# A change to a kernel

A Trainium2 kernel in Tile for eight cores. Each change is traced through the code before it is run; then its result is given, and at the end why.

## The inputs

From the reference program:

~~~python
D_MODEL = 1024
BATCH = 1
SEQ = 512
DEPTH = 2
GRID_W = 64
CTX_LEN = 256
EPS = 1e-6
F_FLOOR = 1e-20
N_MOD = 6
HG_WIDTH = 512
HG_HEADS = 4
HG_DIM = HG_WIDTH // HG_HEADS
CHUNK = 16
SC_WIDTH = 512
SC_HALF = SC_WIDTH // 2
CONV_W = 3
IN_COLS = 5 * HG_WIDTH + 3 * SC_WIDTH
SPLITS = tuple(HG_WIDTH * i for i in range(1, 6)) + (5 * HG_WIDTH + SC_WIDTH, 5 * HG_WIDTH + 2 * SC_WIDTH)
PEER_HEADS = 8
PEER_QDIM = 256
PEER_HALF = PEER_QDIM // 2
N_KEYS = 128
N_EXPERTS = N_KEYS * N_KEYS
PEER_TOPK = 16
PEER_BLOCK = 128
kernel_name = 'hybrid_hgrn2_shortconv_peer_dit'
_drawn_inputs = setup_float32
def setup_float32(seed: int = 0) -> dict:
    key = jax.random.key(0)
    ks = jax.random.split(key, 17)
    nrm = lambda k, shape, scale: jax.random.normal(k, shape, jnp.float32) * scale
    mix_w = HG_WIDTH + SC_WIDTH
    return {
        'x': nrm(ks[0], (BATCH, SEQ, D_MODEL), 1.0),
        'c': nrm(ks[1], (BATCH, D_MODEL), 1.0),
        'ctx': nrm(ks[2], (BATCH, CTX_LEN, D_MODEL), 1.0),
        'c_ctx': nrm(ks[3], (D_MODEL,), 1.0),
        'w_mod': nrm(ks[4], (DEPTH, D_MODEL, N_MOD * D_MODEL), 0.5 * D_MODEL ** -0.5),
        'b_mod': nrm(ks[5], (DEPTH, N_MOD * D_MODEL), 0.01),
        'norm1_g': 1.0 + nrm(ks[6], (DEPTH, D_MODEL), 0.1),
        'norm2_g': 1.0 + nrm(ks[7], (DEPTH, D_MODEL), 0.1),
        'w_in': nrm(ks[8], (DEPTH, D_MODEL, IN_COLS), D_MODEL ** -0.5),
        'conv_w': nrm(ks[9], (DEPTH, CONV_W, SC_WIDTH), CONV_W ** -0.5),
        'w_out': nrm(ks[10], (DEPTH, mix_w, D_MODEL), mix_w ** -0.5),
        'lb_logits': nrm(ks[11], (DEPTH, 2, HG_WIDTH), 0.5),
        'peer_wq': nrm(ks[12], (DEPTH, D_MODEL, PEER_HEADS * PEER_QDIM), D_MODEL ** -0.5),
        'peer_subkeys': nrm(ks[13], (DEPTH, PEER_HEADS, 2, N_KEYS, PEER_HALF), PEER_HALF ** -0.5),
        'peer_u': nrm(ks[14], (DEPTH, N_EXPERTS, D_MODEL), D_MODEL ** -0.5),
        'peer_v': nrm(ks[15], (DEPTH, N_EXPERTS, D_MODEL), PEER_HEADS ** -0.5),
        'final_g': 1.0 + nrm(ks[16], (D_MODEL,), 0.1),
    }
def setup_float32(seed=0):
    import zlib
    import numpy as np
    out = dict(_drawn_inputs(seed))
    spreads = {}
    factors = {'ctx': 32.958, 'c_ctx': 21.648}
    for name, (base, spread) in spreads.items():
        noise = np.random.default_rng([zlib.crc32(name.encode()), seed]).standard_normal(out[name].shape)
        drawn = base * np.exp(spread * noise) if base else spread * noise
        out[name] = __import__('jax').numpy.asarray(drawn.astype(out[name].dtype))
    for name, factor in factors.items():
        out[name] = (out[name] * factor).astype(out[name].dtype)
    return out
def setup_inputs():
    return {k: jnp.asarray(v).astype(jnp.bfloat16) for k, v in setup_float32(0).items()}
~~~

## The kernel

This version passes the check below. Parts that the changes do not touch are left out, as marked.

~~~python
import numpy as np
from concourse import mybir
import concourse.bass as bass
BF = mybir.dt.bfloat16
F32 = mybir.dt.float32
I32 = mybir.dt.int32
A = mybir.AluOpType
AF = mybir.ActivationFunctionType
AX = mybir.AxisListType
ET = mybir.EngineType
RG = [list(range(8))]
EPS = 1e-6
# ... lines 13 to 15 left out
CT = 8
# ... lines 17 to 28 left out
def body(tc, ins, outs):
    nc = tc.nc
    V, S, G, T = nc.vector, nc.scalar, nc.gpsimd, nc.tensor
    dma = nc.sync.dma_start
    pid = nc.sync.partition_id()
    def ag(o, i, pat="R p f -> S p R f"):
        with tc.collective(replica_groups=RG, shared_outs=[o], sems=1) as cc:
            (r,) = cc.sems
            inc = cc.remote_dma_broadcast_einops(o, i, remote_sem=r, repeat=pat)
            cc.wait_inc(r, inc, acquire=[o])
    def a2a(o, i, pat="R p S f -> S p R f"):
        with tc.collective(replica_groups=RG, shared_outs=[o], sems=1) as cc:
            (r,) = cc.sems
            inc = cc.remote_dma_broadcast_einops(o, i, remote_sem=r, rearrange=pat)
            cc.wait_inc(r, inc, acquire=[o])
    def rs(o, i, pat="R p S f -> S p f"):
        with tc.collective(replica_groups=RG, shared_outs=[o], shared_ins=[i], sems=1) as cc:
            (r,) = cc.sems
            inc = cc.remote_dma_broadcast_einops(o, i, remote_sem=r, reduce=pat, op=A.add)
            cc.wait_inc(r, inc, acquire=[o], acquire_for_writing=[i])
# ... lines 49 to 64 left out
        .astype(np.float32), name="c_mat")
# ... lines 66 to 72 left out
    with tc.sbuf_pool(name="pers", bufs=1) as P, tc.psum_pool(name="psa", bufs=3) as PA, tc.psum_pool(name="psb", bufs=5) as PB:
# ... lines 74 to 84 left out
        MB = P.tile([128, 8, 20], F32, name="MB")
# ... lines 86 to 91 left out
        SF = P.tile([128, 6, 128], BF, name="SF")
        SB = P.tile([128, 6, 128], BF, name="SB")
# ... lines 94 to 96 left out
        skT = P.tile([128, 16, 128], BF, name="skT")
# ... lines 98 to 104 left out
        ik = P.tile([128, 128, CT], BF, name="ik")
# ... lines 106 to 110 left out
        WO = P.tile([128, 8, 1024], BF, name="WO")
# ... lines 112 to 132 left out
            dma(out=WC[:, :, 64:128], in_=w[:, :, bass.ds(o + 2560, 64)])
            dma(out=WC[:, :, 0:64], in_=w[:, :, bass.ds(o + 3072, 64)])
        def load_wc(l):
            w, o = win(l)
# ... lines 137 to 147 stand in the diff
            wv_ = ins["peer_wq"][l].rearrange("(k p) c -> p k c", p=128)
            for q in qs:
                dma(out=wq[:, :, 512 * q:512 * q + 512], in_=wv_[:, :, 512 * q:512 * q + 512])
        def load_v(l, q):
            pv = ins["peer_v"][l].rearrange("(j p) d -> p j d", p=128)
            dma(out=VV[:, 2 * q:2 * q + 2, :], in_=pv[:, 2 * q:2 * q + 2, :])
        def sumsq(a, b, halves=False):
            sq = P.tile([128, 8, 96], BF, name="sq", tag="sq", bufs=1)
# ... lines 156 to 164 left out
        def warm(rhs, n):
            p = psB([128, 512])
            for _ in range(n):
                T.matmul(p[:], lhsT=ident, rhs=rhs, start=True, stop=True)
# ... lines 169 to 174 left out
        SEGX, SEGC = (0, 64, 0), (64, 96, 1)
        def squares(a, b):
            sq = P.tile([128, 8, 96], BF, name="sq", tag="sq", bufs=1)
# ... lines 178 to 185 left out
        def norm_seg(l, gs, seg, after, post=None, split=False):
            norm_b(norm_a(l, gs, seg), after, post, split)
        def norm_a(l, gs, seg):
            a, b, c = seg
            sq = squares(a, b)
            xa = P.tile([128, 8, 64], F32, name="xa", tag="xa", bufs=1)
            V.tensor_tensor(out=xa[:, :, 0:b - a], in0=xT[:, :, a:b], in1=bc(mod(l, gs, c), 2, [128, 8, b - a]), op=A.mult)
            return l, gs, seg, sq, xa
        def norm_b(args, after, post=None, split=False):
# ... lines 195 to 197 left out
            rt = P.tile([128, 96], F32, name="rt", tag="rt", bufs=1)
            pow_rstd(rt[:, a:b], p[:, a:b])
            if post is not None:
                post()
            d = hc if c else hx
            for E_, k0, k1 in ([(V, 0, 4), (G, 6, 8), (V, 4, 6)] if split else [(V, 0, 4), (V, 4, 8)]):
                E_.tensor_tensor(out=xa[:, k0:k1, 0:n], in0=xa[:, k0:k1, 0:n], in1=bc(rt[:, a:b], 1, [128, k1 - k0, n]), op=A.mult)
                E_.tensor_tensor(out=d[:, k0:k1], in0=xa[:, k0:k1, 0:n], in1=bc(mod(l, gs - 1, c)[:, k0:k1], 2, [128, k1 - k0, n]), op=A.add)
            after()
        def norm2(l, gs, fill):
            rt = P.tile([128, 96], F32, name="rt", tag="rt", bufs=1)
            xa = P.tile([128, 8, 64], F32, name="xa", tag="xa", bufs=1)
            xac = P.tile([128, 8, 32], F32, name="xac", tag="xac", bufs=1)
            p = sumsq(0, 96, True)
            V.tensor_tensor(out=xa[:], in0=xT[:, :, 0:64], in1=bc(mod(l, gs, 0), 2, [128, 8, 64]), op=A.mult)
            G.tensor_tensor(out=xac[:], in0=xT[:, :, 64:96], in1=bc(mod(l, gs, 1), 2, [128, 8, 32]), op=A.mult)
            pow_rstd(rt[:], p[:])
            fill()
            G.tensor_tensor(out=xac[:], in0=xac[:], in1=bc(rt[:, 64:96], 1, [128, 8, 32]), op=A.mult)
            V.tensor_tensor(out=xa[:], in0=xa[:], in1=bc(rt[:, 0:64], 1, [128, 8, 64]), op=A.mult)
            V.tensor_tensor(out=hq[:, :, 0:64], in0=xa[:], in1=bc(mod(l, gs - 1, 0), 2, [128, 8, 64]), op=A.add)
            G.tensor_tensor(out=hq[:, :, 64:96], in0=xac[:], in1=bc(mod(l, gs - 1, 1), 2, [128, 8, 32]), op=A.add)
            S.activation(hx[:], hq[:, :, 0:64], AF.Copy)
            S.activation(hc[:], hq[:, :, 64:96], AF.Copy)
            ag_x(True)
        def HXk(k):
            return HXs[k // 4][:, :, k % 4, :]
        def ag_x(with_c=False):
# ... lines 226 to 228 left out
            with tc.collective(replica_groups=RG, shared_outs=[o for o, _ in parts], sems=len(parts)) as cc:
                sems = cc.sems
                incs = [cc.remote_dma_broadcast_einops(o.rearrange("p r k t -> p r (k t)"), i.rearrange("p k t -> p (k t)"),
                                                       remote_sem=sm, repeat="R p f -> S p R f") for sm, (o, i) in zip(sems, parts)]
                for sm, inc, (o, _) in zip(sems, incs, parts):
                    cc.wait_inc(sm, inc, acquire=[o])
        def ag_c(mid=lambda: None):
            o, i = HC[:].rearrange("p r k t -> p r (k t)"), hc[:].rearrange("p k t -> p (k t)")
            with tc.collective(replica_groups=RG, shared_outs=[o], sems=1) as cc:
                (r,) = cc.sems
                inc = cc.remote_dma_broadcast_einops(o, i, remote_sem=r, repeat="R p f -> S p R f")
                mid()
                cc.wait_inc(r, inc, acquire=[o])
        with tc.sbuf_pool(name="pro", bufs=1) as R:
# ... lines 243 to 303 left out
            msA = R.tile([128, 4], F32, name="msA")
            V.tensor_tensor(out=msA[:].rearrange("p (g c) -> p g c", c=2), in0=pm[:], in1=bc(ng[:, 0:2], 2, [128, 2, 2]), op=A.add)
            rt0 = R.tile([128, 96], F32, name="rt0")
            xa0 = R.tile([128, 8, 96], F32, name="xa0")
            pow_rstd(rt0[:], pss[:])
            table("sigmoid_and_others")
            for (a, b, c) in (SEGX, SEGC):
                V.tensor_tensor(out=xa0[:, :, a:b], in0=xT[:, :, a:b], in1=bc(rt0[:, a:b], 1, [128, 8, b - a]), op=A.mult)
            ag(MA[:].rearrange("p (r j) c -> p r (j c)", r=8), msA[:])
            V.tensor_scalar(out=MA[:, 8:16, :], in0=MA[:, 8:16, :], scalar1=1.0, scalar2=None, op0=A.add)
            V.tensor_tensor(out=MA[:, 8:16, :], in0=MA[:, 8:16, :], in1=bc(ng[:, 2:10], 2, [128, 8, 2]), op=A.mult)
            for (a, b, c), d, fn in ((SEGX, hx, ag_x), (SEGC, hc, ag_c)):
                for E_, k0, k1 in ([(V, 0, 8)] if c else [(V, 0, 4), (G, 6, 8), (V, 4, 6)]):
                    E_.tensor_tensor(out=xa0[:, k0:k1, a:b], in0=xa0[:, k0:k1, a:b], in1=bc(mod(0, 1, c)[:, k0:k1], 2, [128, k1 - k0, b - a]), op=A.mult)
                    E_.tensor_tensor(out=d[:, k0:k1], in0=xa0[:, k0:k1, a:b], in1=bc(mod(0, 0, c)[:, k0:k1], 2, [128, k1 - k0, b - a]), op=A.add)
                fn()
                S.activation(hq[:, :, a:b], d[:], AF.Copy)
# ... lines 321 to 324 left out
            warm(hx[:].rearrange("p k t -> p (k t)"), 6)
            for t in (AD, AT, SF, SB):
# ... lines 327 to 348 left out
            def mods_ag():
                msB = P.tile([128, 20], F32, name="msB")
                V.tensor_tensor(out=msB[:].rearrange("p (g c) -> p g c", c=2), in0=mb[0][:], in1=bc(ng[:, 18:28], 2, [128, 10, 2]), op=A.add)
                return msB
            def mods_b2():
                G.tensor_copy(MD0[:].rearrange("p (r j) c -> p r (j c)", r=8), MB[:, :, 0:8])
                G.tensor_copy(MD1[:].rearrange("p (r j) c -> p r (j c)", r=8), MB[:, :, 8:20])
                for t, i, n in ((MD0, 2, 28), (MD1, 1, 10), (MD1, 4, 36)):
                    m_ = t[:, 8 * i:8 * i + 8, :]
                    G.tensor_scalar(out=m_, in0=m_, scalar1=1.0, scalar2=None, op0=A.add)
                    G.tensor_tensor(out=m_, in0=m_, in1=bc(ng[:, n:n + 8], 2, [128, 8, 2]), op=A.mult)
        def sk_t(l, q):
            pk = psB([128, 8, 128], BF)
            for i in range(8):
# ... lines 363 to 370 stand in the diff
            full = l == 0
            nl = 96 if full else 64
            xr_ = HXk
            cr_ = lambda k: HC[:, :, k, :]
            def projx(W, m, k0=0, k1=8, p=None):
                if p is None:
# ... lines 377 to 386 left out
            kf = X.tile([128, 768], F32, name="kf") if not full else None
            Q0 = X.tile([128, 768], BF, name="Q0")
            QP = X.tile([128, 768], BF, name="QP")
# ... lines 390 to 394 left out
            ST = X.tile([128, 5, 128], F32, name="ST")
            tots = {0: f}
            m = 1
            while m < 128:
# ... lines 399 to 403 left out
            ocv = X.tile([64, 8, nl], BF, name="ocv")
            cvr = X.tile([64, 8, nl], BF, name="cvr")
            cv2 = X.tile([128, 4, nl], BF, name="cv2")
            gs = X.tile([128, 4, nl], F32, name="gs")
            osb = X.tile([128, 8, nl], F32, name="osb")
            opr = X.tile([128, 8, nl], F32, name="opr")
            osum = X.tile([128, 4, nl], F32, name="osum")
            og = X.tile([128, 4, nl], F32, name="og")
            osq = X.tile([128, 4, nl], BF, name="osq")
            orc = X.tile([128, 4, nl], BF, name="orc")
            ro = X.tile([128, 4 * nl], F32, name="ro")
            gps = []
            def gate_mm(h):
                if h == 0:
                    gps.append(psA([128, 4, 96]))
                pg = gps[0]
                for k in range(8):
                    T.matmul(pg[:, h, 0:nl], lhsT=WG[:, k, 128 * h:128 * h + 128], rhs=(hq[:, k, :] if full else hx[:, k, :]), start=k == 0, stop=k == 7)
                if h == 3:
                    S.activation(gs[:], pg[:, :, 0:nl], AF.Sigmoid)
            def gate_ev():
                V.tensor_tensor(out=gs[:], in0=gps[0][:, :, 0:nl], in1=gs[:], op=A.mult)
# ... lines 426 to 428 left out
            def zgate_a(p, a, b):
                sl = slice(b - 1, a - 1 if a else None, -1)
                kd = KS if full else kf
# ... lines 432 to 462 left out
            GX, GC = (2, 6), (0, 2)
            def vx_ev(p):
                S.activation(vT[:, 256:768], p, AF.Copy)
            def vcp():
# ... lines 467 to 472 left out
            def upd(g, m, q=True, E_=None):
                E_ = E_ or (G if g == GC else V)
# ... lines 475 to 529 left out
            def vals_t(g):
                pvt = psB([128, 4, 128], BF)
                for n, p in enumerate(range(*g)):
                    T.transpose(pvt[:, n, :], vT[:, 128 * p:128 * p + 128], ident)
                S.activation(v[:, g[0]:g[1], :], pvt[:, 0:g[1] - g[0], :], AF.Copy)
            def vals_r(g):
                prx = psB([128, 4, 128])
                T.matmul(prx[:, 0:g[1] - g[0]], lhsT=J, rhs=v[:, g[0]:g[1], :], start=True, stop=True)
                S.activation(vr[:, g[0]:g[1], :], prx[:, 0:g[1] - g[0]], AF.Copy)
# ... lines 539 to 541 left out
            def cut_proj(W, m, ev, n=4):
                st_ = [None]
# ... lines 544 to 554 left out
            def ux_a():
                S.activation(bg[:, 0:512], hvs[0], AF.Copy)
            def ux_b():
# ... lines 558 to 563 left out
            def conv2x_a():
# ... lines 565 to 571 left out
            def conv2x_b():
# ... lines 573 to 602 left out
            def chain(groups, items, per, slots=None, last={}):
                bud = [0.0]
                def slot():
# ... lines 606 to 610 left out
                    while items and bud[0] > 0:
                        cost, fn = items.pop(0)
# ... lines 613 to 643 left out
                while m < 128:
                    for g in groups:
                        if m == 1 and g in first:
                            continue
# ... lines 648 to 651 left out
                        else:
                            kt_ev(list(range(*g))[:3 if g == GX else 2], 0 if g == GX else 1)
                            last.get(g, lambda: None)()
# ... lines 655 to 657 left out
                while items:
                    items.pop(0)[1]()
                assert not slots
            def ocv_mul():
                ocvx()
                if full:
                    ocvc()
            def ocv_send():
                if full:
                    msB = mods_ag()
                    with tc.collective(replica_groups=RG, shared_outs=[cvr[:], MB[:]], sems=2) as cc:
                        s1, s2 = cc.sems
                        i1 = cc.remote_dma_broadcast_einops(cvr[:], ocv[:], remote_sem=s1, rearrange="R p S f -> S p R f")
                        i2 = cc.remote_dma_broadcast_einops(MB[:], msB[:], remote_sem=s2, repeat="R p f -> S p R f")
                        cc.wait_inc(s1, i1, acquire=[cvr[:]])
                        cc.wait_inc(s2, i2, acquire=[MB[:]])
# ... lines 674 to 676 left out
                load_q(l, (0 if full else 1,))
            def kt_ev(ps_, gi):
                ps_ = list(ps_)
                pk = psB([128, 4, 128], BF)
                for n, p in enumerate(ps_):
                    T.transpose(pk[:, n, :], KS[:, 128 * p:128 * p + 128], ident)
                if gi:
                    V.tensor_copy(KT[:, ps_[0]:ps_[-1] + 1, :], pk[:, 0:len(ps_), :])
                else:
                    S.activation(KT[:, ps_[0]:ps_[-1] + 1, :], pk[:, 0:len(ps_), :], AF.Copy)
            natb = [1, 0, 5, 4, 3, 2]
            def loc_mm(ps_):
                pl = psB([128, 4, 128])
                for n, p in enumerate(ps_):
# ... lines 691 to 693 left out
            def states(plc, plx):
                tot = tots[64]
                for p in range(5):
                    pl = plc[:, p, :] if p < 2 else plx[:, p - 2, :]
                    if p == 0:
                        V.tensor_copy(ST[:, 0, :], pl)
# ... lines 700 to 719 stand in the diff
                zgate(zc, 0, 256)
                qev(qc, 0, 256)
                S.activation(cg[64:128, 512:768], qc[64:128], AF.Copy)
                wv_ = cut_proj(WV, 128, vx_ev)
                items = cut_proj(WC, 128, cx_ev) + wv_ + [(0, ux), (0.85, conv1c), (0.3, lambda: vals_t(GX)), (0.85, vcp), (0, uc), (0.3, lambda: vals_r(GX))] \
                    + [(0.5, conv2x_a), (0.15, lambda: vals_t(GC)), (0.7, conv2x_b), (0.2, lambda: vals_r(GC)), (0.4, conv2c)] \
                    + [(0.5, lambda h=h: mods_b(h)) for h in range(3)]
                def last_x():
                    mods_b(3)
                    ad_copies(lambda o, i: S.activation(o, i, AF.Copy), *GC)
                    ad_copies(V.tensor_copy, *GX)
                    ocv_mul()
                chain([GX, GC], items, 0.65, last={GX: last_x, GC: lambda: mods_b(4)})
                ocv_send()
            else:
                def zcp():
                    zgate_a(projc(WZ, 128), 0, 256)
                def zcd():
                    V.tensor_scalar(out=f[:, 0:256], in0=f[:, 0:256], scalar1=lb[:, 1:2], scalar2=lb[:, 0:1], op0=A.mult, op1=A.add)
                    V.tensor_scalar(out=f[:, 0:256], in0=f[:, 0:256], scalar1=1e-20, scalar2=None, op0=A.max)
                    for p in range(2):
                        fr = f[:, 128 * p + 127:(128 * p - 1 if p else None):-1]
                        V.tensor_tensor_scan(WS[:, p, 127::-1], fr, zs[:], 1.0, A.mult, A.add)
                    V.scalar_tensor_tensor(out=KS[:, 0:256].rearrange("p (n t) -> p n t", n=2), in0=kf[:, 0:256].rearrange("p (n t) -> p n t", n=2),
                                           scalar=lb[:, 1:2], in1=WS[:, :, 1:129], op0=A.mult, op1=A.mult)
                    V.tensor_copy(tots[64][:, 0:2], WS[:, :, 0])
                WS = X.tile([128, 2, 129], F32, name="WS")
                zs = X.tile([128, 128], F32, name="zs")
                G.memset(WS[:], 1.0)
# ... lines 749 to 760 stand in the diff
                po = psA([128, 4, 128])
                for i in range(4):
                    outs_a(i, 2, 4, po)
            if full:
                plc = loc_mm([0, 1])
                plx = loc_mm([2, 3, 4])
                po = psA([128, 4, 128])
                for i in range(4):
                    outs_a(i, 2, 4, po)
                pc_ = psA([128, 2, 128])
                for i in range(2):
                    outs_a(i, 0, 2, pc_)
            else:
                plc = loc_mm([0, 1])
            states(plc, plx)
            if not full:
                for h in range(4):
# ... lines 778 to 790 stand in the diff
            S.activation(cv2[0:64], cvv[:, :, 0, :], AF.Copy)
            if full:
                mods_b2()
                for h in range(4):
                    gate_mm(h)
            table("natural_log_exp_and_others")
            py = [psA([128, 4, 96]) for _ in range(2)]
            if full:
# ... lines 799 to 809 stand in the diff
                for k in range(4):
                    T.matmul(py[dt // 4][:, dt % 4, 0:nl], lhsT=WO[:, 4 + k, 128 * dt:128 * dt + 128], rhs=cv2[:, k, :], start=k == 0 and dt % 4 == 0, stop=False)
            warm(WO[:, 0, 0:512], 3 if full else 1)
            ov = opr[:].rearrange("p (h w) t -> p h w t", w=2)
            V.tensor_tensor(out=osum[:], in0=ov[:, :, 0, :], in1=ov[:, :, 1, :], op=A.add)
            V.tensor_tensor(out=osq[:], in0=osum[:], in1=osum[:], op=A.mult)
            pn = psB([128, 4, 96])
            T.matmul(pn[:, :, 0:nl], lhsT=on128, rhs=osq[:], start=True, stop=True)
            if full:
                gate_ev()
# ... lines 820 to 870 stand in the diff
            elif l == 0 and j in (3, 7, 9, 11):
                {3: load_wa, 7: load_wb, 9: load_wc, 11: load_w2}[j](1)
        def peer(l, X, hook, last=None):
            full = l == 0
            NT = 96 if full else 64
            nhp = 12 if full else 8
            nh = nhp // 2
            act = R1[:, 0:16 * 8 * NT].rearrange("p (j r t) -> p j r t", j=16, r=8)
            qts = {}
            for n, q in enumerate((0, 2, 1, 3)):
                pq = psA([128, 4, 96])
# ... lines 882 to 892 stand in the diff
                p = psB([128, 4, 128])
                for l4 in range(4):
                    for g in range(2):
                        i = 8 * g + 4 * xi + l4
                        T.matmul(p[64 * g:64 * g + 64, l4, :], lhsT=qts[i // 4][:, i % 4, 0:64], rhs=skT[:, i, :], start=True, stop=True)
                scs.append(p)
            if full:
                p = psB([128, 4, 128])
                for l4 in range(4):
                    for g in range(4):
                        T.matmul(p[32 * g:32 * g + 32, l4, :], lhsT=qts[g][:, l4, 64:96], rhs=skT[:, 4 * g + l4, :], start=True, stop=True, tile_position=(0, 32 * g))
                scs.append(p)
            Eb = X.tile([128, 8, 16, 32], BF, name="GS", tag="GS", bufs=1)
# ... lines 906 to 924 left out
            sel = X.tile([128, 3, NT], BF, name="sel")
            st = []
            def prep(xi):
                def fn():
                    V.scalar_tensor_tensor(out=E[:, 4 * xi:4 * xi + 4].bitcast(I32), in0=scs[xi][:].bitcast(I32), scalar=-128,
                                           in1=bc(ii[:], 1, [128, 4, 128]), op0=A.bitwise_and, op1=A.bitwise_or)
                return fn
            def top1(i0, i1):
                def fn():
                    for i in range(i0, i1):
                        V.max(VI[:, 0, i, 0:8], E[:, i, :])
                    for i in range(i0, i1):
                        V.match_replace(out=E[:, i, :], in_to_replace=VI[:, 0, i, 0:8], in_values=E[:, i, :], imm_value=-3e38)
                    for i in range(i0, i1):
                        V.max(VI[:, 0, i, 8:16], E[:, i, :])
                return fn
            for xi in range(nhp // 4):
                prep(xi)()
            for i in range(0, nhp, 2):
                st.append((1.25, top1(i, i + 2), None))
            def cands():
# ... lines 946 to 953 left out
                for (a0, a1) in ((0, 1), (1, 2), (2, 3), (3, 4), (4, 5), (5, 8), (8, 16)):
                    na, nb = a1 - a0, 16 // (a0 + 1)
                    V.tensor_tensor(out=dst[:, :, off:off + na * nb].rearrange("t h (a b) -> t h a b", b=nb),
                                    in0=bc(src[:, :, 0, a0:a1], 3, [128, n2, na, nb]),
                                    in1=bc(src[:, :, 1, 0:nb], 2, [128, n2, na, nb]), op=A.add)
# ... lines 959 to 963 left out
            def top16(src, dst, h0, h1):
                def fn():
                    for h in range(h0, h1):
                        V.max(dst[:, h, 0:8], src[:, h, :])
                    for h in range(h0, h1):
                        V.match_replace(out=TM[:, h, :], in_to_replace=dst[:, h, 0:8], in_values=src[:, h, :], imm_value=-3e38)
                    for h in range(h0, h1):
                        V.max(dst[:, h, 8:16], TM[:, h, :])
# ... lines 972 to 983 left out
            def gate2():
                V.tensor_tensor(out=EX[:], in0=EX[:], in1=MK[:], op=A.mult)
                V.tensor_tensor(out=EX[:], in0=EX[:], in1=MP[:], op=A.add)
            st.append((0.8, gate2, None))
            for h in range(0, nh, 3 if nh == 6 else 2):
                st.append((1.2, top16(EX, PBv, h, h + (3 if nh == 6 else 2)), None))
            def unpack():
# ... lines 991 to 995 left out
                V.scalar_tensor_tensor(out=GE[:], in0=KF[:], scalar=-2.0, in1=PBv[:], op0=A.mult, op1=A.add)
# ... lines 997 to 1000 left out
            def selt():
                pt = psB([128, 3, 96], BF)
                for i in range(3):
# ... lines 1004 to 1006 left out
                    if full:
# ... lines 1008 to 1010 left out
                V.tensor_copy(sel[:], pt[:, :, 0:NT])
            st.append((2.0, unpack, selt))
            GSs = {}
            chunks = [(0, 32), (32, 64), (64, 96)] if full else [(0, 32), (32, 56), (56, 64)]
            nb_ = [(b - a) // CT for a, b in chunks]
            def batch(c, s):
                t0 = chunks[c][0] + CT * s
                n = chunks[c][1] - chunks[c][0]
                ee = {}
                def now():
                    e2 = X.tile([128, 128, CT], BF, name="e2", tag="e2", bufs=2)
                    e1 = X.tile([128, 128, CT], BF, name="e1", tag="e1", bufs=2)
                    V.tensor_tensor(out=e2[:], in0=ik[:], in1=bc(sel[:, 1, t0:t0 + CT], 1, [128, 128, CT]), op=A.is_equal)
                    V.tensor_tensor(out=e1[:], in0=ik[:], in1=bc(sel[:, 0, t0:t0 + CT], 1, [128, 128, CT]), op=A.is_equal)
                    V.tensor_tensor(out=e1[:], in0=e1[:], in1=bc(sel[:, 2, t0:t0 + CT], 1, [128, 128, CT]), op=A.mult)
                    ee[0] = (e1, e2)
                def later():
                    e1, e2 = ee[0]
                    if s == 0:
                        GSs[c] = X.tile([128, 8, 16, 32], BF, name="GS", tag="GS", bufs=1)
                    gs_ = GSs[c][:].rearrange("p s i t -> p (s i t)")[:, 0:128 * n].rearrange("p (s i t) -> p s i t", s=8, i=16)
                    for w in range(CT // 4):
                        pg = psB([128, 4, 128])
                        for i in range(4):
                            t = 4 * w + i
                            T.matmul(pg[:, i, :], lhsT=e2[:, :, t], rhs=e1[:, :, t], start=True, stop=True)
                        q0 = CT * s + 4 * w
                        o = gs_[:, :, :, q0:q0 + 4].rearrange("p s i t -> p t (s i)")
                        S.activation(o, pg[:], AF.Copy)
                    if s == nb_[c] - 1:
                        if c:
                            mults(c - 1)
                        gr = X.tile([128, 8, 16, 32], BF, name="GR", tag="GR", bufs=1)
# ... lines 1044 to 1046 left out
                return (2.0, now, later)
            nch = 3
            for c in range(nch):
                for s in range(nb_[c]):
# ... lines 1051 to 1060 stand in the diff
                    budget -= cost
                    if later is not None:
                        pend.append(later)
                        if later is selt:
                            break
                return budget
            def u_m(j):
                uT = uTs.pop(j)
                pz = psA([128, 8, 64])
# ... lines 1070 to 1075 stand in the diff
                        T.matmul(pz[:], lhsT=uT[:, k, :], rhs=HC[:, :, k, :], start=k == 0, stop=k == 7)
                    S.activation(act[:, j, :, 64:96], pz[:], AF.Gelu)
            ustep = 3.6 if full else 2.7
# ... lines 1079 to 1086 stand in the diff
                elif pend:
                    pump(0)
            while len(st) > rest:
                pump(0.1, rest)
# ... lines 1091 to 1102 stand in the diff
                rs(yr.rearrange("p d t -> p (d t)"), ys.rearrange("p s d t -> p s (d t)"))
                yrs[c] = yr
            def finish(c, V=V, k0=0, k1=8):
                a, b = chunks[c]
                yr = yrs[c][:, k0:k1]
                t = P.tile([128, 8, 32], F32, name="yt", tag="yt", bufs=1)[:, k0:k1, 0:b - a]
                V.tensor_tensor(out=t, in0=yr, in1=bc(mod(l, 5, 1 if a >= 64 else 0)[:, k0:k1], 2, [128, k1 - k0, b - a]), op=A.mult)
                V.tensor_tensor(out=xT[:, k0:k1, a:b], in0=xT[:, k0:k1, a:b], in1=t, op=A.add)
            def send_half(h, ys):
                k = slice(4 * h, 4 * h + 4)
                if h == 0:
                    yrs[2] = P.tile([128, 8, 32], BF, name="YR", tag="YR", bufs=2)
                rs(yrs[2][:, k].rearrange("p d t -> p (d t)"), ys[:, :, k, :].rearrange("p s d t -> p s (d t)"))
            done = set()
            def mults(c):
                if c in done:
                    return
                done.add(c)
                a, b = chunks[c]
                gr = GSs[("r", c)]
                for q in range(4):
                    av = act[:, 4 * q:4 * q + 4, :, a:b]
                    V.tensor_tensor(out=av, in0=av, in1=gr[:, :, 4 * q:4 * q + 4, :].rearrange("p r j t -> p j r t"), op=A.mult)
            pumps = {(0, 0): 3, (0, 1): 3, (0, 2): 0, (0, 3): 3} if full else {(0, 0): 3}
            pump(3)
# ... lines 1128 to 1135 stand in the diff
                        dt = 2 * d2 + dd
                        for j in range(16):
                            T.matmul(py[:, dd], lhsT=VV[:, j, 128 * dt:128 * dt + 128], rhs=act[:, j, :, a:b], start=j == 0, stop=j == 15)
                    if d2 == 1 and (c == 1 or c and full):
                        finish(c - 1)
                        hook(c, 0)
                    S.activation(ys[:, :, 2 * d2:2 * d2 + 2, :].rearrange("p s d t -> p d s t"), py[:], AF.Copy)
# ... lines 1143 to 1147 left out
                    if full and c == 2 and d2 == 2:
                        send_half(0, ys)
                        finish(2, G, 0, 4)
                        hook(c, 9)
                    if full and c == 2 and d2 == 1:
# ... lines 1153 to 1158 stand in the diff
                    send(c, ys)
            return finish
        def load_next():
            load_sk(1)
            for j in range(3):
                load_un(1, j)
        nrm = {}
        def ctx_0(k0, k1):
            if k0 == 0:
                nrm[0] = P.tile([128, 8, 32], F32, name="xac", tag="xac", bufs=1)
            G.tensor_tensor(out=nrm[0][:, k0:k1], in0=xT[:, k0:k1, 64:96], in1=bc(mod(1, 1, 1)[:, k0:k1], 2, [128, k1 - k0, 32]), op=A.mult)
        with tc.sbuf_pool(name="mix0", bufs=1, reuse_waits="tile") as X:
            mixer(0, X, None)
        with tc.sbuf_pool(name="peer0", bufs=1, reuse_waits="tile") as X:
            def hook0(c, i):
                if c == 1 and i == 0:
                    load_next()
                if c == 2 and i == 0:
                    nrm[1] = norm_a(1, 1, SEGX)
                if c == 2 and i == 1 and 1 in nrm:
                    norm_b(nrm.pop(1), ag_x)
# ... lines 1180 to 1183 left out
        def ctx_a():
            finish0(2, G, 4, 8)
            sq = P.tile([128, 8, 96], BF, name="sq", tag="sq", bufs=1)
# ... lines 1187 to 1191 left out
            load_q(1, (0,))
        def ctx_b(early, mid):
            sq, xa = nrm[0]
            p = psB([128, 32])
            for k in range(8):
                T.matmul(p[:], lhsT=on1024, rhs=sq[:, k, 64:96], start=k == 0, stop=k == 7)
            rt = P.tile([128, 96], F32, name="rt", tag="rt", bufs=1)
            pow_rstd(rt[:, 64:96], p[:])
            early()
            table("sigmoid_and_others")
            G.tensor_tensor(out=xa[:], in0=xa[:], in1=bc(rt[:, 64:96], 1, [128, 8, 32]), op=A.mult)
            G.tensor_tensor(out=hc[:], in0=xa[:], in1=bc(mod(1, 0, 1), 2, [128, 8, 32]), op=A.add)
            ag_c(mid)
            gate(HC[0:1, 0, 0, 0:1])
            load_q(1, (2,))
        with tc.sbuf_pool(name="mix1", bufs=1, reuse_waits="tile") as X:
            mixer(1, X, (ctx_a, ctx_b))
        FIN = [(0, 32, 0), (32, 56, 32), (56, 64, 64)]
        def final_a(h):
            a, b, _ = FIN[h]
            sq = squares(a, b)
            xa = P.tile([128, 8, 64], F32, name="xa", tag="xa", bufs=1)[:, :, 0:b - a]
            V.tensor_tensor(out=xa, in0=xT[:, :, a:b], in1=bc(ng[:, 44:52], 2, [128, 8, b - a]), op=A.mult)
            return sq, xa
        def final_b(h, X, sq, xa):
            a, b, _ = FIN[h]
# ... lines 1218 to 1222 left out
        def final_c(h, ob):
# ... lines 1224 to 1226 left out
            for k0 in (0, 4):
# ... lines 1228 to 1230 left out
                pts.append(pt)
            return pts
        def final_d(h, pts):
# ... lines 1234 to 1236 left out
            for i, pt in enumerate(pts):
                o, p = ot[:, 512 * i:512 * i + 512], pt[q].rearrange("t k d -> t (k d)")
                V.tensor_copy(o, p)
        def out_dma(h):
            a, b, q0 = FIN[h]
# ... lines 1242 to 1255 stand in the diff
            def hook1(c, i):
                if i == 0:
                    fs[0] = final_a(0)
                elif i == 1:
# ... lines 1260 to 1262 left out
            finish1 = peer(1, X, hook1, last_send)
            warm(busy, 4)
# ... lines 1265 to 1267 left out
            warm(busy, 4)
            finish1(2)
            ob2 = final_b(2, F, *final_a(2))
            warm(busy, 2)
            final_d(1, p1)
            final_d(2, final_c(2, ob2()))
            ag(WO[32:72], ot12)
            out_dma(1)
            out_dma(2)
        return
~~~

## The check

Each version is built for the chip and then run in the instruction-level simulator with its race detector on. The run must end, and the outputs must be finite and agree with the reference within bounds. A version can fail by a data race, a semaphore race, a deadlock, NaN or inf, wrong values, a read of memory that it has not written, or a refusal by the build. The simulator fills memory that was never written with NaN and refuses most reads of bytes that still belong to an earlier tile. Tile gives a tile its slot at its first write; tiles of one tag take their slots in the order in which the code first writes them, while other ready work may be reordered; a deadlock over slots is found when the kernel is built.

## Change 1, to the kernel above

~~~diff
--- before.py
+++ after.py
@@ -137,11 +137,12 @@
             dma(out=WG[:], in_=w[:, :, 2048:2560])
         def load_w2(l):
             dma(out=WO[:], in_=ins["w_out"][l].rearrange("(k p) d -> p k d", p=128))
-        uns = {}
+        uns, seen = {}, set()
         def load_un(l, j):
             un = P.tile([128, 1024], BF, name="un", tag="un", bufs=3)
             dma(out=un[:], in_=ins["peer_u"][l, 128 * j:128 * j + 128, :])
             uns[(l, j)] = un
+            seen.add((l, j))
         def load_sk(l):
             dma(out=skn[:], in_=ins["peer_subkeys"][l].rearrange("h w k q -> (h w k) q").rearrange("(p n) q -> p n q", n=16))
         def load_q(l, qs):
@@ -363,8 +364,11 @@
                 T.transpose(pk[:, i, :], skn[:, 8 * q + i, :], ident)
             skp.append((q, pk))
         skp = []
-        def sk_ev():
+        def sk_ev(E_=None):
             for q, pk in skp:
+                if E_ is not None and q == 0:
+                    E_.tensor_copy(skT[:].rearrange("q h (a n) -> q n (h a)", n=16)[:, 8 * q:8 * q + 8, :], pk[:])
+                    continue
                 S.activation(skT[:].rearrange("q h (a n) -> q n (h a)", n=16)[:, 8 * q:8 * q + 8, :], pk[:], AF.Copy)
             skp.clear()
         def mixer(l, X, ctx_path):
@@ -700,20 +704,29 @@
                     else:
                         V.scalar_tensor_tensor(out=ST[:, p, :], in0=ST[:, p - 1, :], scalar=tot[:, p:p + 1], in1=pl, op0=A.mult, op1=A.add)
                     S.activation(SF[0:64, p + 1, :], ST[0:64, p, :], AF.Copy)
-                    S.activation(SB[64:128, p + 1, :], ST[64:128, p, :], AF.Copy)
+                    if p < 4:
+                        S.activation(SB[64:128, p + 1, :], ST[64:128, p, :], AF.Copy)
+                    else:
+                        V.tensor_copy(SB[64:128, p + 1, :], ST[64:128, p, :])
             def outs_a(i, base, cnt, po):
                 pfw, pbw = base + i, base + cnt - 1 - i
                 o = po[:, i, :]
                 T.matmul(o, lhsT=v[:, pfw, :], rhs=AT[:, 0, pfw, :], start=i == 0, stop=False)
                 T.matmul(o, lhsT=vr[:, pfw, :], rhs=AT[:, 1, pbw, 127::-1], start=False, stop=False)
-            def outs_b(i, base, cnt, po):
-                pfw, pbw = base + i, base + cnt - 1 - i
-                o = po[:, i, :]
-                if pfw:
-                    T.matmul(o, lhsT=SF[:, pfw, :], rhs=QP[:, 128 * pfw:128 * pfw + 128], start=False, stop=i == cnt - 1 and pbw == 0)
-                if pbw:
-                    lo, hi = 128 * pbw, 128 * pbw + 127
-                    T.matmul(o, lhsT=SB[:, pbw, :], rhs=QP[:, hi:lo - 1:-1], start=False, stop=i == cnt - 1)
+            def outs_b(base, cnt, po):
+                ops = []
+                for i in range(cnt):
+                    pfw, pbw = base + i, base + cnt - 1 - i
+                    if pfw:
+                        ops.append((pfw, i, SF[:, pfw, :], QP[:, 128 * pfw:128 * pfw + 128]))
+                    if pbw:
+                        lo, hi = 128 * pbw, 128 * pbw + 127
+                        ops.append((pbw, i, SB[:, pbw, :], QP[:, hi:lo - 1:-1]))
+                ops.sort(key=lambda o: o[0])
+                left = [sum(o[1] == i for o in ops) for i in range(cnt)]
+                for n, (_, i, st_, q) in enumerate(ops):
+                    left[i] -= 1
+                    T.matmul(po[:, i, :], lhsT=st_, rhs=q, start=False, stop=n == len(ops) - 1)
             if full:
                 zc = projc(WZ, 128)
                 qc = projc(WQ, 128)
@@ -749,12 +762,12 @@
                 G.memset(zs[:], 0.0)
                 ctx_b = ctx_path[1]
                 cx, vv = [fn for _, fn in cut_proj(WC, 128, cx_ev)], [fn for _, fn in cut_proj(WV, 128, vx_ev)]
-                slots = [cx[0:2], cx[2:3], [cx[3], lambda: ctx_b(ux_a, ux_b)], [vv[0]], vv[1:3], [vv[3], conv2x_a], [conv2x_b, lambda: vals_t(GX)],
-                         [zcp, lambda: vals_r(GX)], [vcp], [lambda: vals_t(GC)]]
+                slots = [cx[0:2], cx[2:3], [cx[3], lambda: ctx_b(ux_a, ux_b)], [vv[0]], vv[1:3], [vv[3]], [zcp], [lambda: vals_t(GX), conv2x_a],
+                         [vcp, lambda: vals_r(GX)], [conv2x_b, lambda: vals_t(GC)]]
                 chain([GX], None, 0, slots)
+                zcd()
                 ocv_mul()
                 ocv_send()
-                zcd()
                 plx = loc_mm([2, 3, 4])
                 vals_r(GC)
                 kt_ev([0, 1], 1)
@@ -778,13 +791,10 @@
                     gate_mm(h)
                 gate_ev()
             if full:
-                for i in range(2):
-                    outs_b(i, 0, 2, pc_)
+                outs_b(0, 2, pc_)
                 S.activation(osb[:, :, 64:96], pc_[:].rearrange("p i (h t) -> p (i h) t", h=4), AF.Copy)
-            for i in range(4):
-                outs_b(i, 2, 4, po)
-            S.activation(osb[:, 0:4, 0:64], po[:, 0:2].rearrange("p i (h t) -> p (i h) t", h=2), AF.Copy)
-            V.tensor_copy(osb[:, 4:8, 0:64], po[:, 2:4].rearrange("p i (h t) -> p (i h) t", h=2))
+            outs_b(2, 4, po)
+            S.activation(osb[:, :, 0:64], po[:].rearrange("p i (h t) -> p (i h) t", h=2), AF.Copy)
             a2a(opr[:], osb[:])
             cvv = cvr[:].rearrange("p (q w) t -> p q w t", w=2)
             V.tensor_copy(cv2[64:128], cvv[:, :, 1, :])
@@ -799,11 +809,13 @@
                 taps(1)
                 G.tensor_copy(ik[:], bc(ikf[:], 2, [128, 128, CT]))
                 gate(opr[0:1, 0, 0:1])
-                load_q(0, (2,))
                 for j in range(3):
                     load_un(0, j)
-                load_q(0, (1, 3))
+                load_q(0, (2,))
             else:
+                sk_t(l, 0)
+                sk_t(l, 1)
+                sk_ev(V)
                 gate(opr[0:1, 0, 0:1])
                 load_q(1, (3,))
             for dt in range(8):
@@ -820,51 +832,59 @@
             V.tensor_tensor(out=og[:], in0=osum[:], in1=gs[:], op=A.mult)
             ro3 = ro[:].rearrange("p (h t) -> p h t", h=4)
             pow_rstd(ro3, pn[:, :, 0:nl])
-            sk_t(l, 0)
-            sk_t(l, 1)
-            sk_ev()
-            warm(WO[:, 0, 0:512], 2)
+            if full:
+                sk_t(l, 0)
+                sk_t(l, 1)
+                sk_ev()
+                u_t(l, 0)
+                load_un(l, 3)
+                load_q(0, (1, 3))
+            else:
+                u_t(l, 0)
+                u_t(l, 1)
+                load_un(l, 3)
+                load_un(l, 4)
             V.tensor_tensor(out=orc[:], in0=og[:], in1=ro3, op=A.mult)
             for dt in range(8):
                 for k in range(4):
                     T.matmul(py[dt // 4][:, dt % 4, 0:nl], lhsT=WO[:, k, 128 * dt:128 * dt + 128], rhs=orc[:, k, :], start=False, stop=k == 3 and dt % 4 == 3)
             for hf in range(2):
-                t = X.tile([128, 4, nl], F32, name="gt", tag=f"gt{hf}")
+                t = X.tile([128, 4, nl], F32, name="gt", tag="gt", bufs=1)
                 for a, b, c in ((SEGX, SEGC) if full else (SEGX,)):
                     V.tensor_tensor(out=t[:, :, a:b], in0=py[hf][:, :, a:b], in1=bc(mod(l, 2, c)[:, 4 * hf:4 * hf + 4], 2, [128, 4, b - a]), op=A.mult)
                 V.tensor_tensor(out=xT[:, 4 * hf:4 * hf + 4, 0:nl], in0=xT[:, 4 * hf:4 * hf + 4, 0:nl], in1=t[:], op=A.add)
-            pre = lambda: (u_t(l, 0), u_t(l, 1))
             if full:
-                norm2(l, 4, pre)
+                norm2(l, 4, lambda: (u_t(l, 1), u_t(l, 2)))
+                u_t(l, 3)
             else:
-                norm_seg(l, 4, SEGX, ag_x, pre, True)
-            u_t(l, 2)
+                norm_seg(l, 4, SEGX, ag_x, lambda: (u_t(l, 2), u_t(l, 3)), True)
+                u_t(l, 4)
             u_release(l)
-            warm(WO[:, 0, 0:512], 3)
         uTs = {}
         def u_t(l, j):
             un = uns.pop((l, j))
             pu = psB([128, 8, 128], BF)
             for k in range(8):
                 T.transpose(pu[:, k, :], un[:, 128 * k:128 * k + 128], ident)
-            uT = P.tile([128, 8, 128], BF, name="uT", tag="uT", bufs=3)
-            if j % 3 == 2:
+            uT = P.tile([128, 8, 128], BF, name="uT", tag="uT", bufs=5)
+            if j == npre[l] - 1 or j % 3 == 2 and j >= npre[l]:
                 V.tensor_copy(uT[:], pu[:])
             else:
                 S.activation(uT[:], pu[:], AF.Copy)
             uTs[j] = uT
-            if j < 3:
+            if j < npre[l]:
                 held.append(j)
                 return
             u_loads(l, j)
         held = []
+        npre = (4, 5)
         def u_release(l):
             gate(HXs[1][0:1, 0, 0, 0:1])
             for j in held:
                 u_loads(l, j)
             held.clear()
         def u_loads(l, j):
-            if j + 3 < 16:
+            if j + 3 < 16 and (l, j + 3) not in seen:
                 load_un(l, j + 3)
             if j % 2 == 0:
                 load_v(l, j // 2)
@@ -882,11 +902,13 @@
                 for i in range(4):
                     for k in range(8):
                         T.matmul(pq[:, i, 0:NT], lhsT=wq[:, k, 512 * q + 128 * i:512 * q + 128 * i + 128], rhs=(hq[:, k, :] if full else hx[:, k, :]), start=k == 0, stop=k == 7)
-                qt = X.tile([128, 4, NT], BF, name=f"qt{q}")
+                et = "e1" if n % 2 else "e2"
+                qt = X.tile([128, 128, CT], BF, name=et, tag=et, bufs=2)
+                qt = qt[:].rearrange("p a b -> p (a b)")[:, 0:4 * NT].rearrange("p (i t) -> p i t", i=4)
                 if n % 2:
-                    V.tensor_copy(qt[:], pq[:, :, 0:NT])
+                    V.tensor_copy(qt, pq[:, :, 0:NT])
                 else:
-                    S.activation(qt[:], pq[:, :, 0:NT], AF.Copy)
+                    S.activation(qt, pq[:, :, 0:NT], AF.Copy)
                 qts[q] = qt
             scs = []
             for xi in range(2):
@@ -1051,10 +1073,16 @@
                     st.append(batch(c, s))
             rest = sum(nb_[1:])
             pend = []
+            mid = []
             def pump(budget, stop=0):
                 for fn in pend:
-                    fn()
+                    if fn is selt and full:
+                        mid.append(fn)
+                    else:
+                        fn()
                 pend.clear()
+                if mid:
+                    return budget
                 while len(st) > stop and budget > 0:
                     cost, now, later = st.pop(0)
                     now()
@@ -1070,6 +1098,8 @@
                 for k in range(8):
                     T.matmul(pz[:], lhsT=uT[:, k, :], rhs=HXk(k), start=k == 0, stop=k == 7)
                 S.activation(act[:, j, :, 0:64], pz[:], AF.Gelu)
+                while mid:
+                    mid.pop()()
                 if full:
                     pz = psA([128, 8, 32])
                     for k in range(8):
@@ -1079,8 +1109,8 @@
             acc = 0.0
             for j in range(16):
                 u_m(j)
-                if j < 13:
-                    u_t(l, j + 3)
+                if j + npre[l] < 16:
+                    u_t(l, j + npre[l])
                 acc += ustep - (0.7 if j % 3 == 1 else 0.0)
                 if len(st) > rest:
                     acc = pump(acc, rest)
@@ -1091,12 +1121,23 @@
             pump(0)
             table("natural_log_exp_and_others")
             yrs = {}
+            yss = {}
+            def new_ys(c):
+                n = chunks[c][1] - chunks[c][0]
+                ys = X.tile([128, 8, 8, 32], BF, name="YS", tag="YS", bufs=2)
+                yss[c] = ys[:].rearrange("p s d t -> p (s d t)")[:, 0:64 * n].rearrange("p (s d t) -> p s d t", s=8, d=8)
+                return yss[c]
+            def open_last():
+                new_ys(2)
+                for c in (1, 2):
+                    n = chunks[c][1] - chunks[c][0]
+                    yr = P.tile([128, 8, 32], BF, name="YR", tag="YR", bufs=2)
+                    yrs[c] = yr[:].rearrange("p d t -> p (d t)")[:, 0:8 * n].rearrange("p (d t) -> p d t", d=8)
+                last(0, [yrs[c].rearrange("p d t -> p (d t)") for c in (1, 2)], [yss[c].rearrange("p s d t -> p s (d t)") for c in (1, 2)])
             def send(c, ys):
                 n = chunks[c][1] - chunks[c][0]
-                if c == 2 and last is not None:
-                    yr = P.tile([128, 8, 32], BF, name="YR", tag="YR", bufs=2)
-                    yrs[c] = yr[:].rearrange("p d t -> p (d t)")[:, 0:8 * n].rearrange("p (d t) -> p d t", d=8)
-                    last(yrs[c].rearrange("p d t -> p (d t)"), ys.rearrange("p s d t -> p s (d t)"))
+                if last is not None and c:
+                    last(c, yrs[c].rearrange("p d t -> p (d t)"), ys.rearrange("p s d t -> p s (d t)"))
                     return
                 yr = P.tile([128, 8, 32], BF, name="YR", tag="YR", bufs=2)
                 yr = yr[:].rearrange("p d t -> p (d t)")[:, 0:8 * n].rearrange("p (d t) -> p d t", d=8)
@@ -1128,8 +1169,7 @@
             for c, (a, b) in enumerate(chunks):
                 n = b - a
                 mults(c)
-                ys = X.tile([128, 8, 8, 32], BF, name="YS", tag="YS", bufs=2)
-                ys = ys[:].rearrange("p s d t -> p (s d t)")[:, 0:64 * n].rearrange("p (s d t) -> p s d t", s=8, d=8)
+                ys = new_ys(c) if c not in yss else yss[c]
                 for d2 in range(4):
                     py = psA([128, 2, 8, n])
                     for dd in range(2):
@@ -1153,6 +1193,8 @@
                         hook(c, 1)
                     elif d2 >= 2 and (c == 1 or c and full):
                         hook(c, d2 - 1)
+                if c == 1 and last is not None:
+                    open_last()
                 if full and c == 2:
                     send_half(1, ys)
                 else:
@@ -1242,14 +1284,23 @@
             dma(out=outs[0][0].rearrange("(r t) d -> t r d", t=64)[a:b], in_=WO[q0:q0 + b - a])
         ot0 = skn[0:32].rearrange("p a b -> p (a b)")[:, 0:1024]
         ot12 = skn[32:72].rearrange("p a b -> p (a b)")[:, 0:1024]
-        def last_send(o, i):
-            with tc.collective(replica_groups=RG, shared_outs=[WO[0:32], o], shared_ins=[i], sems=2) as cc:
-                s1, s2 = cc.sems
-                i1 = cc.remote_dma_broadcast_einops(WO[0:32], ot0, remote_sem=s1, repeat="R p f -> S p R f")
-                i2 = cc.remote_dma_broadcast_einops(o, i, remote_sem=s2, reduce="R p S f -> S p f", op=A.add)
-                cc.wait_inc(s2, i2, acquire=[o], acquire_for_writing=[i])
-                cc.wait_inc(s1, i1, acquire=[WO[0:32]])
-            out_dma(0)
+        lc = {}
+        def last_send(c, o, i):
+            red = lambda o, i, sm: lc["cc"].remote_dma_broadcast_einops(o, i, remote_sem=sm, reduce="R p S f -> S p f", op=A.add)
+            if c == 0:
+                lc["cm"] = tc.collective(replica_groups=RG, shared_outs=[WO[0:32]] + o, shared_ins=i, sems=3)
+                lc["cc"] = lc["cm"].__enter__()
+                return
+            cc = lc["cc"]
+            sm = cc.sems[c]
+            inc = red(o, i, sm)
+            if c == 1:
+                lc["i"] = cc.remote_dma_broadcast_einops(WO[0:32], ot0, remote_sem=cc.sems[0], repeat="R p f -> S p R f")
+            cc.wait_inc(sm, inc, acquire=[o], acquire_for_writing=[i])
+            if c == 2:
+                cc.wait_inc(cc.sems[0], lc["i"], acquire=[WO[0:32]])
+                lc["cm"].__exit__(None, None, None)
+                out_dma(0)
         with tc.sbuf_pool(name="fin", bufs=1, reuse_waits="tile") as F, tc.sbuf_pool(name="peer1", bufs=1, reuse_waits="tile") as X:
             fs = {}
             busy = HXs[0][:, 0:2].rearrange("p r k t -> p (r k t)")
~~~

### Trace

1. The hunks, in the diff's order.
 - `seen` records the loaded `un` pairs. `sk_ev(E_)` may copy q=0 on Vector.
 - `states` writes SB[64:128, 5] on Vector. `outs_b` becomes one sorted list.
 - The layer 1 `slots` are reordered, and `zcd` moves before `ocv_mul`.
 - `osb` is evacuated by one activation. `load_q` and `load_un` are reordered.
 - Layer 1 `sk_t` moves earlier. `u_t` is called ahead 4 or 5 times (`npre`), and uT goes from 3 to 5 bufs. `gt` becomes one tag, and some `warm` calls go.
 - `qt` lives in tags e1/e2. `selt` is delayed through `mid`.
 - YS for chunk 2 and YR for chunks 1 and 2 are made in `open_last`. One collective with 3 semaphores spans both sends.

2. `sk_ev(V)`: Vector reads a bf16 PSUM tile and writes SBUF, which is legal. Both copies write skT at different heads. In layer 1 `skn` was refilled by `load_sk(1)` in `load_next`, and `ot0`, which also lives in skn, is written only in peer 1. skT's last layer 0 reads are in peer 0. Traced accesses order these.

3. `outs_b(2, 4, po)`: i=0 gives (2,SF),(5,SB); i=1 gives (3),(4); i=2 gives (4),(3); i=3 gives (5),(2). Sorted: 2,2,3,3,4,4,5,5, eight matmuls, two for each column block. Does the new order upset `has_written`? `outs_a` has start=True only for i=0, which clears the whole bank's bits; its remaining matmuls write every block. The PSUM page of the Trainium skill says that a matmul without the first flag adds where the bit is set, so the eight add in any order. stop falls on the last one, and the skill gives it no hardware effect. `outs_b(0, 2, pc_)`: (1,0,SB[1]) and (1,1,SF[1]), the same set as before. `left` is unused.

4. `states`: for p=4, Vector writes SB[64:128, 5, :] from ST[64:128, 4, :], both in SBUF at partition 64. The evacuation `po[:].rearrange("p i (h t) -> p (i h) t", h=2)` is [128,8,64], matching `osb[:, :, 0:64]`. The sum is unchanged.

5. Slots: ten lists before and ten after, so `assert not slots` sees the same count. vals_t(GX) reads vT 256:768, written by vx_ev from vv[3] in slot 6; it stands in slot 8. vals_r(GX) in slot 9 reads v[2:6] after that. vals_t(GC) in slot 10 follows vcp in slot 9. conv2x_a (8) precedes conv2x_b (10), and ocv_mul follows. `zcp` in slot 7 supplies f and kf to `zcd`, now right after the chain; tots[64] exists by then. kt_ev([0,1], 1) still follows the KS write. The conv bodies are left out; the full path already runs vcp before conv2x_a.

6. `un`, layer 0: un0..un2 fill three slots. `u_t(0,0)` transposes un0, then `load_un(0,3)` takes its slot. The fill makes u_t 1 and 2, then u_t 3. held=[0,1,2,3] at release: j=0 skips 3, which is in `seen`, and loads V 0; j=1 loads 4; j=2 loads 5 and V 1; j=3 loads 6. All earlier un are consumed. In peer, step j=0 does u_m(0) then u_t(0,4), which loads 7 and V 2. The last u_t is j=11 with 15. No pair is missing and none is loaded twice.

7. `un`, layer 1: load_next gives 0..2. After u_t 0 and 1, tiles 3 and 4 take those slots. u_t 2, 3, 4 follow. Release loads 5, 6, 7. Peer step 0 pops uT 0 and then u_t(1,5) takes its slot: five live at most, with bufs=5. Does a sync-queue load wait on something behind it? For its slot load_un(1,3) waits only on PE transposes of data already loaded, so no cycle appears.

8. `load_q(0,(1,3))` moves after load_un(0,3); peer reads q in the order 0,2,1,3, and all four are issued before peer. Space: uT adds 4096 B in pers; gt gives back 1536 B in mix0 and qt 4 x 768 B in peer0. The full total cannot be formed from the printed lines.

9. `qt` in e2,e1,e2,e1: 768 elements at most, of 1024. Two tiles of each tag fill two slots. A batch's e2 reuses the first one after the score matmuls, which are coded before any `now()`. There is no deadlock: those matmuls depend on no batch.

10. `mid`: can `while len(st) > rest: pump(0.1, rest)` spin for ever when selt lands in mid after the last u_m? With selt pended, the next pump moves it to mid and returns; the next u_m runs it before its context matmuls. The costs shown up to unpack are 7.5 for top1, a few for candidates, gate2 0.8, top16 pairs and 2.0 for unpack, against about 3.4 each trip, so selt is pended around the middle of 16 trips. A batch's now(), which reads `sel`, cannot be issued meanwhile, since pump returns on mid. The middle costs are left out, but the margin is wide.

11. The last collective. At c=1, after its four d2 groups, `open_last` makes YS for chunk 2 and YR for chunks 1 and 2, and enters with `sems=3`. YS bufs=2: chunk 2 takes chunk 0's slot, and rs(0) acquired that one for writing. YR bufs=2: chunk 0's YR was read by finish(0) at c=1, d2=1, and chunk 2's takes the slot after chunk 1's. No cycle.

12. Semaphores: c=1 uses sems[1], the WO broadcast sems[0], c=2 sems[2]. Each has one kind of increment and one wait, so no count is shared. `lc["i"]` is waited for at c=2, before `out_dma(0)`. Is ot0 written before the c=1 send? Layer 1 hooks run only for c=1, d2=1..3, and `send` follows them; the earlier version sent ot0 after the same hooks. Its writer's call is in left out lines.

13. Chunk 2's YS is named in `shared_ins` at entry but written afterwards by `S.activation(ys...)`. Could a peer read it too early? `acquire_for_writing=[i]` shows that remote parties read i. If readiness is signalled only at entry, the second reduction would race. If it is tied to each reduce call, the activations precede `red(o, i, sm)` for c=2 and are ordered. The printed lines do not show which; the Trainium skill does not say. Ordinary work inside an open collective is established by ag_c's `mid()`. Sizes: both lists carry AP views with 8*n columns, n=24 and 8, as reduce needs.

14. Weighing: PSUM groups, slots, loads and the mid queue all close. The one open place is step 13, where a race or a refusal is possible but not shown. The riskiest new access is the remote read of chunk 2's YS. The line nearest to closing it is `inc = red(o, i, sm)`, issued only after ys is complete. The forecast is a pass with moderate confidence; the alternative is a data race at that place.

Verdict before the run: it passes the check (chance of passing: 64 in 100).

### Result

The version failed with a data race.

~~~text
concourse.bass_interp.WorkerRaceCondition: Worker process crashed during simulation: 1 (exit code 1), 2 (exit code 1), 3 (exit code 1), 4 (exit code 1), 5 (exit code 1), 6 (exit code 1), 7 (exit code 1), 8 (exit code 1)
Worker 1 raised bass_rust.RaceCondition: Multi-core race on YS_4657: prior op issued by core 0, current op issued by core 4 (detected on core 0)
READ(YS_4657) without proper synchronization with prior op WRITE(YS_4657) which is core 0 Activation instruction #261, but this READ is only synchronized with core 0 Activation instructions through #260.
Prior Instruction I-4698 : ACT Activation wait:S[PE_88]>=2947 out=[dt.bfloat16@YS_4657_set:[[2048, 128], [8, 2], [64, 8], [1, 8]]] in=[dt.float32@pa_4665_set:[[128, 128], [1, 128]], 0, 1, 0] func=ActivationFunctionType.Copy  update:S[Activation_88]++1 layer=timed_kernel
Current Instruction I-4801 :  PL RemoteDMABroadcastHostgenTriggerAnt wait:S[Activation_88]>=262 out=[dt.bfloat16@YR_4659_set:[[256, 128], [1, 64]]] in=[dt.bfloat16@YS_4657_set:[[2048, 128], [1, 512]]] contiguous_bytes=128 remote_sem=107 remote_sem_name=collective_6_88 local_sem_update=SyncUpdate(sync_type='semaphore', id=129, ant_name='DMAHOSTGEN1_88', update_mode='sem-add-imm', update_value=16, update_reg=None) src_stride_d=128 src_stride_i=262144 src_stride_j=0 dst_stride_s=0 dst_stride_i=262144 dst_stride_j=0 dim_i=128 dim_j=1 dst_shared=False cce=1 cce_dtype=6 replica_group_size=8 port_pee [cut]
Prior Instruction Traceback:
File "kernel.py", line 28, in kernel
body(tc, ins, outs)
File "kernel.py", line 1314, in body
finish1 = peer(1, X, hook1, last_send)
File "kernel.py", line 1182, in peer
S.activation(ys[:, :, 2 * d2:2 * d2 + 2, :].rearrange("p s d t -> p d s t"), py[:], AF.Copy)
~~~

## Trying a fix

Step 13 of the trace found this fault, at chunk 2: `YR_4659` has 64 columns, 8*8. Core 4's pull of core 0's `YS_4657` is ordered only through core 0's Activation #260, while #261 writes that tile; the wait for 262 is on core 4's own count. A collective entered after the writes supplies the order.

~~~diff
--- before.py
+++ after.py
@@ -1134,5 +1134,4 @@
                     yr = P.tile([128, 8, 32], BF, name="YR", tag="YR", bufs=2)
                     yrs[c] = yr[:].rearrange("p d t -> p (d t)")[:, 0:8 * n].rearrange("p (d t) -> p d t", d=8)
-                last(0, [yrs[c].rearrange("p d t -> p (d t)") for c in (1, 2)], [yss[c].rearrange("p s d t -> p s (d t)") for c in (1, 2)])
             def send(c, ys):
                 n = chunks[c][1] - chunks[c][0]
@@ -1285,20 +1284,15 @@
         ot0 = skn[0:32].rearrange("p a b -> p (a b)")[:, 0:1024]
         ot12 = skn[32:72].rearrange("p a b -> p (a b)")[:, 0:1024]
-        lc = {}
         def last_send(c, o, i):
-            red = lambda o, i, sm: lc["cc"].remote_dma_broadcast_einops(o, i, remote_sem=sm, reduce="R p S f -> S p f", op=A.add)
-            if c == 0:
-                lc["cm"] = tc.collective(replica_groups=RG, shared_outs=[WO[0:32]] + o, shared_ins=i, sems=3)
-                lc["cc"] = lc["cm"].__enter__()
-                return
-            cc = lc["cc"]
-            sm = cc.sems[c]
-            inc = red(o, i, sm)
-            if c == 1:
-                lc["i"] = cc.remote_dma_broadcast_einops(WO[0:32], ot0, remote_sem=cc.sems[0], repeat="R p f -> S p R f")
-            cc.wait_inc(sm, inc, acquire=[o], acquire_for_writing=[i])
+            wo = [WO[0:32]] if c == 1 else []
+            with tc.collective(replica_groups=RG, shared_outs=wo + [o], shared_ins=[i], sems=3 - c) as cc:
+                sems = list(cc.sems)
+                inc = cc.remote_dma_broadcast_einops(o, i, remote_sem=sems[0], reduce="R p S f -> S p f", op=A.add)
+                if c == 1:
+                    i1 = cc.remote_dma_broadcast_einops(WO[0:32], ot0, remote_sem=sems[1], repeat="R p f -> S p R f")
+                cc.wait_inc(sems[0], inc, acquire=[o], acquire_for_writing=[i])
+                if c == 1:
+                    cc.wait_inc(sems[1], i1, acquire=[WO[0:32]])
             if c == 2:
-                cc.wait_inc(cc.sems[0], lc["i"], acquire=[WO[0:32]])
-                lc["cm"].__exit__(None, None, None)
                 out_dma(0)
         with tc.sbuf_pool(name="fin", bufs=1, reuse_waits="tile") as F, tc.sbuf_pool(name="peer1", bufs=1, reuse_waits="tile") as X:
~~~

Each reduction now enters its collective after its own source is complete, so the readiness that peers receive covers every Activation write of that chunk. The early WO broadcast stays with chunk 1, and three semaphores remain in all. The risk is a second fault behind the first: `ot0` written in a left-out line after the chunk 1 send, or wrong values from the reordered slots. Both seem unlikely, so a pass is expected. Chance of passing: 82 in 100.

The patched version passed the check.

The run confirms that entering a collective after chunk 2's `YS` is written removes the race; the patched version was not run on a chip. The patch cures the fault. It gives up the single entry shared by both sends and keeps chunk 1's send together with the early `WO[0:32]` broadcast. It also leaves `open_last` making the tiles, which is harmless. No hunk of the change was tested alone.

## Why change 1 failed

Readiness is given where a collective is entered, and a broadcast with `reduce=` is a read in which each receiver pulls its slice from all eight cores' sources (settled from the tools' source). Where the entry is the only readiness that the peers receive, as here, the last write that the peers are to read from a `shared_ins` buffer therefore has to precede the entry on its own core. Before the change both `rs` and `last_send` entered only after every `S.activation(ys...)` write of the part being sent, which is half a chunk in `send_half`.

A chip could be harmed too: nothing printed holds core 4's read behind core 0's write, so a core running ahead could sum stale partials. Not run.

The trace in hindsight. Step 13 asked the right question, and step 14 then let it go: "The line nearest to closing it is `inc = red(o, i, sm)`, issued only after ys is complete." That line orders the read behind the issuing core's own activations and says nothing about the other seven sources.

Step 13 treated readiness at entry and readiness at each reduce call as equally open. The printed code leaned one way. `shared_ins` is an argument of `tc.collective`, the reduce call takes no ready argument, and both `rs` and the `last_send` before the change enter only once `i` is written. The patched version returns to that order.

The precedent from `ag_c` is true of ordinary work but does not cover this case. Its `mid()` runs `ux_b`, whose body is left out. The collective there pushes `hc`, written before entry, and declares no `shared_ins`.

Step 14 named this access as the riskiest and a data race as the alternative, yet forecast a pass.

Two smaller statements were false without bearing on the failure. In step 2 the two copies into `skT` do not write different heads: the slice `8 * q:8 * q + 8` runs over `n`, so each copy writes different key columns of all heads. In step 9 `qt` holds `4 * NT`, at most 384 elements; 768 is its size in bytes.

To carry over. When a collective is opened early or merged over several sends, and its entry is the only readiness that the peers receive, check for every `shared_ins` buffer of a `reduce=` read that the last write which the peers are to read precedes the entry on every core, since local order before the reduce call covers only the issuing core's source.
